# A change to a kernel

A Trainium2 kernel in raw Bass. Each change is traced through the code before it is run; then its result is given, and at the end why.

## The inputs

From the reference program:

~~~python
D_MODEL = 1024
BATCH = 1
SEQ = 256
DEPTH = 1
D_MIX = D_MODEL
N_MIXERS = 4
GROUP_W = D_MIX // N_MIXERS
HEAD_DIM = 64
N_HEADS_GROUP = GROUP_W // HEAD_DIM
QK_SCALE = HEAD_DIM ** -0.5
POOL_WINDOWS = (2, 4, 8, 16)
POOL_CH = GROUP_W // len(POOL_WINDOWS)
MAX_WINDOW = 16
RWKV_DECAY_LORA = 64
RWKV_A_LORA = 64
RWKV_GATE_LORA = 128
RWKV_COLS = 3 * GROUP_W + RWKV_DECAY_LORA + RWKV_A_LORA + RWKV_GATE_LORA
RWKV_GN_EPS = 64e-5
GLA_GATE_LORA = 16
GLA_GATE_TAU = 16.0
GLA_COLS = 4 * GROUP_W + GLA_GATE_LORA
CHUNK = 64
D_IN = GROUP_W + 4 * GROUP_W + RWKV_COLS + GLA_COLS
D_FF = 2816
NORM_EPS = 1e-6
GATE_FLOOR = 1e-30
DEPTH_2 = 2
GRID_W = 64
NA_HEADS = 16
NA_HEAD_DIM = D_MODEL // NA_HEADS
NA_WIN_H = 8
NA_WIN_W = 16
MLA_HEADS = 16
MLA_Q_LORA = D_MODEL // 4
MLA_KV_LORA = D_MODEL // 8
MLA_NOPE = 64
MLA_ROPE = 32
MLA_V = 64
ROPE_THETA = 10000.0
Q_BLOCK = 128
FFN_DIM = 2816
N_EXPERTS = 8
TOP_K = 2
EXPERT_DIM = 1792
_drawn_inputs = setup_inputs
def setup_inputs(seed=0):
    out = dict(first_inputs(seed))
    for name, value in second_inputs(seed + 1).items():
        if name != "x":
            out[name + "_2"] = value
    return out
def setup_inputs(seed=0):
    import zlib
    import numpy as np
    out = dict(_drawn_inputs(seed))
    spreads = {}
    factors = {'pool_b': 6.183,
     'rwkv_k_k': 3.78,
     'rwkv_ln_b': 8.0,
     'na_rpb_2': 4.934,
     'mla_q_norm_2': 8.0,
     'mla_kv_norm_2': 8.0,
     'final_norm_2': 5.563}
    for name, (base, spread) in spreads.items():
        noise = np.random.default_rng([zlib.crc32(name.encode()), seed]).standard_normal(out[name].shape)
        drawn = base * np.exp(spread * noise) if base else spread * noise
        out[name] = __import__('jax').numpy.asarray(drawn.astype(out[name].dtype))
    for name, factor in factors.items():
        out[name] = (out[name] * factor).astype(out[name].dtype)
    return out
~~~

## The kernel

This version passes the check below. Parts that the changes do not touch are left out, as marked.

~~~python
from itertools import zip_longest
from contextlib import ExitStack
import numpy as np
import concourse.bass as bass
from concourse import mybir
F32 = mybir.dt.float32
F32R = mybir.dt.float32r
BF16 = mybir.dt.bfloat16
U32 = mybir.dt.uint32
ALU = mybir.AluOpType
ACT = mybir.ActivationFunctionType
AX_X = mybir.AxisListType.X
P = 128
T = 256
D = 1024
KT = D // P
NB = T // P
CW = 256
CHUNK = KT * CW
# ... lines 20 to 26 left out
HD = 64
# ... lines 28 to 33 left out
ADA_T = 3
ADA_UNITS = 2 * 6 * D // (ADA_T * P)
MODS = 6 * KT
AH = 16
GRID = 64
ROWS = T // GRID
WIN_H, WIN_W = 8, 16
QL, ROPE, QH = 256, 32, 96
EPS = 1e-6
# ... lines 43 to 56 left out
def shape_constants():
# ... lines 58 to 62 left out
    r, u = np.arange(P)[:, None] % RCHUNK, np.arange(RCHUNK)[None, :]
    main["steps"] = np.concatenate([r < u, r <= u], axis=1)
# ... lines 65 to 69 left out
    main["inner1T"] = (r // 2 == u // 2) & (r % 2 == 1) & (u % 2 == 0)
    main["rest"] = np.zeros((P, P))
    main["chunkkeep"] = np.broadcast_to((np.arange(T) % RCHUNK != 0)[None, :], (P, T))
    j = GRID - 1 - np.arange(P)[:, None] % GRID
    k, first = np.arange(T)[None, :] % GRID, np.clip(j - WIN_W // 2, 0, GRID - WIN_W)
    attn = {"window": np.where((k >= first) & (k < first + WIN_W), 0.0, NEG)}
    n = ROPE // 4
    inv = (np.float32(10000.0) ** (-np.arange(n, dtype=np.float32) / np.float32(n))).astype(np.float32)
# ... lines 78 to 93 stand in the diff
    def pack(parts):
        at, where = 0, {}
        for name, a in parts.items():
            where[name] = (at, a.shape[1])
            at += a.shape[1]
        return np.ascontiguousarray(np.concatenate([a.astype(np.float32) for a in parts.values()], 1)), where
    return pack(main), pack(attn)
class Lane:
# ... lines 102 to 105 left out
    def wait(self, *marks):
        for m in marks:
            if m is None:
                continue
            sem, value = m
            if value > 0 and self.seen.get(sem.name, 0) < value:
                self.seen[sem.name] = value
                self.queue.append(lambda e, s=sem, v=value: e.wait_ge(s, v))
    def step(self, make, *after):
        self.wait(*after)
        self.n += 1
        self.queue.append(lambda e: make(e).then_inc(self.sem, 1))
        return self.mark()
# ... lines 119 to 128 left out
def build_program(nc, a, out):
    (_, MAIN), (_, ATT) = shape_constants()
    stack = ExitStack()
    with stack:
        def sb(name, shape, dt=F32, ctx=stack):
            return ctx.enter_context(nc.sbuf_tensor("sb_" + name, shape, dt))
        def sem(name):
            return stack.enter_context(nc.semaphore(name))
        bank = [stack.enter_context(nc.psum_tensor(f"bank{i}", [P, 512], F32)) for i in range(8)]
# ... lines 138 to 149 left out
        rstd = sb("rstd", [P, 2, T])
# ... lines 151 to 165 left out
        spare = ada_raw[:, :, :].rearrange("p k n -> p (k n)")
# ... lines 167 to 172 left out
        ident, ones = C("ident"), C("ones")
        def dma(lane, dst, src, name, *after):
            s = sem("in_" + name)
            lane.wait(*after)
            lane.queue.append(lambda e: e.dma_start(dst, src).then_inc(s, 16))
            return (s, 16)
# ... lines 179 to 181 left out
        def meet():
            release()
            for l in (pe, act, dve, pool):
                l.wait(*scratch_free[0])
# ... lines 186 to 191 left out
        turn = [0]
# ... lines 193 to 202 left out
        act.wait(*m_eps)
        for l in (pe, dve, pool):
            l.wait(got_main)
# ... lines 206 to 208 left out
        def high(e, s, n):
            e.wait_ge(s_raw[s], 16 * n + 16)
            e.wait_ge(s_used[s], n + 1)
            e.activation(whi[s][:, :], raw[s][:, :], ACT.Copy).then_inc(s_hi[s], 1)
# ... lines 213 to 215 left out
        def fetch(src):
            if split_ahead and src is not None and split_ahead[0][2] is src:
                s, nth, _ = split_ahead.pop(0)
# ... lines 219 to 239 left out
        def ahead_apart(src):
# ... lines 241 to 248 left out
            def high_half(i):
                if i == 0:
                    def run(e):
                        e.wait_ge(s_raw[s], 16 * nth + 16)
                        e.wait_ge(s_used[s], nth + 1)
                        e.activation(whi[s][:, 0:half], raw[s][:, 0:half], ACT.Copy).then_inc(s_piece, 1)
                else:
                    def run(e):
                        e.activation(whi[s][:, half:], raw[s][:, half:], ACT.Copy).then_inc(s_hi[s], 1)
# ... lines 258 to 271 left out
        def product(e, dst, w, x_parts, first, last, skip=False):
# ... lines 273 to 288 left out
        def inv_root(dst, src, scale, eps, *after):
            bias = epss[:, 0:1] if eps == EPS else epss[:, 1:2]
            m = act.step(lambda e: e.activation(dst, src, ACT.Sqrt, bias=bias, scale=scale), *after)
            return dve.step(lambda e: e.reciprocal(dst, dst), m)
        def split_pair(k, *after):
            mh = act.step(lambda e: e.activation(xhi[:, k:k + 2, :], xn[:, k:k + 2, :], ACT.Copy), *after)
            ml = dve.step(lambda e: e.tensor_tensor(xlo[:, k:k + 2, :], xn[:, k:k + 2, :], xhi[:, k:k + 2, :],
# ... lines 296 to 305 left out
        s_turned, s_xn, s_high, s_low = (sem("xn_" + n) for n in ("turned", "scaled", "high", "low"))
# ... lines 307 to 319 left out
        def advance(acc, form, row=None, m_row=None, scale_row=None, m_scale=None, end=False):
# ... lines 321 to 329 left out
            def v_add(e, i):
# ... lines 331 to 333 left out
                if form == "half":
                    e.scalar_tensor_tensor(dst, src, 0.5, dst, ALU.mult, ALU.add).then_inc(s_sum, 1)
                elif form == "plain":
                    e.tensor_tensor(dst, src, dst, ALU.add).then_inc(s_sum, 1)
                else:
                    t = (sq if f else rstd)[:, :, :].rearrange("p k t -> p (k t)")
                    if i == 0:
                        e.wait_ge(*m_row)
                    e.tensor_tensor(t, src, row[:, f * 512:(f + 1) * 512], ALU.mult).then_inc(s_scaled, 1)
                    e.wait_ge(s_scaled, g0 + i + 1)
                    e.tensor_tensor(dst, t, dst, ALU.add).then_inc(s_sum, 1)
            def v_part(e, b):
                e.wait_ge(s_sq, 4 * q0 + 2 * b + 1)
                e.tensor_scalar(part[:, b:b + 1], sums[:, b, 0:1], EPS, None, ALU.add).then_inc(s_part, 1)
            def v_inverse(e, b):
# ... lines 349 to 351 left out
                if scale_row is None:
                    e.tensor_scalar(diag(b), ident, root[:, b:b + 1], None, ALU.mult).then_inc(s_diag, 1)
# ... lines 354 to 387 left out
            def a_root(e, b):
                e.wait_ge(s_part, NB * q0 + b + 1)
                e.wait_ge(s_sq, 4 * q0 + 2 * b + 2)
                e.activation(root[:, b:b + 1], sums[:, b, 1:2], ACT.Sqrt, bias=part[:, b:b + 1]).then_inc(s_root, 1)
# ... lines 392 to 406 left out
        def advance_twice(acc, weight, m_weight, y):
# ... lines 408 to 414 left out
            def v_add(e, i):
                b, f = HALVES[i]
                e.wait_ge(*acc[i])
                e.scalar_tensor_tensor(halves(x, b, f), bank[i][:, :], 0.5, halves(x, b, f),
                                       ALU.mult, ALU.add).then_inc(s_sum, 1)
# ... lines 420 to 423 left out
            def v_sums(e, b):
                e.wait_ge(s_sq2, 4 * b + 3)
                e.tensor_scalar(first_root[:, b:b + 1], sums[:, b, 0:1], sums[:, b, 1:2], EPS, ALU.add, ALU.add).then_inc(s_small, 1)
                e.wait_ge(s_small, 4 * b + 1)
                e.tensor_scalar(part[:, b:b + 1], first_root[:, b:b + 1], EPS, sums2[:, b, 0:1], ALU.mult, ALU.add).then_inc(s_small, 1)
            def v_inverse(e, b):
# ... lines 430 to 432 left out
                e.tensor_scalar(diag(b), ident, root[:, b:b + 1], None, ALU.mult).then_inc(s_diag, 1)
# ... lines 434 to 445 left out
            def act_part(e):
                for b in range(NB):
                    for n, (f, ready, z, kept) in enumerate((
# ... lines 449 to 451 left out
                        e.wait_ge(ready, (s0 if z is x else 0) + 2 * b + f + 1)
# ... lines 453 to 458 left out
                    e.activation(root[:, b:b + 1], sums2[:, b, 1:2], ACT.Sqrt, bias=part[:, b:b + 1]).then_inc(s_both, 1)
# ... lines 460 to 467 left out
        def spread(added, gain, shift, keep, act_at=(), dve_at=(), src=None):
# ... lines 469 to 485 left out
            def act_alone(e):
                for i in range(2):
                    e.wait_ge(s_turned, t0 + i + 1)
                    for k in (i, i + 4):
                        e.activation(xn[:, k, :], tile(k), ACT.Identity, scale=gain(k), bias=shift(k)).then_inc(s_half_act, 1)
            def dve_alone(e):
                for i in range(2):
                    e.wait_ge(s_turned, t0 + i + 3)
                    for k in (i + 2, i + 6):
                        e.tensor_scalar(xn[:, k, :], tile(k), gain(k), shift(k), ALU.mult, ALU.add).then_inc(s_half_dve, 1)
# ... lines 496 to 534 left out
        s_ada_raw, s_ada, s_cact = sem("ada_landed"), sem("ada_summed"), sem("condition_ready")
# ... lines 536 to 538 left out
        def ffn(w, n, ada_first, ada_n, parts, following, ada_after=None, weight=None, rolled=False, prelude=None, halved=None,
# ... lines 540 to 567 left out
            def sp_ada(e, j):
                if ada_first + j:
                    e.wait_ge(s_ada, ada_first + j)
                e.dma_start(ada_raw[:, :, :], a["ada"][ada_first + j]).then_inc(s_ada_raw, 16)
            def a_hhi(e, j):
# ... lines 573 to 575 left out
                e.activation(hbuf(j)[0][:, :, :], h[:, :, :], ACT.Copy).then_inc(s_hhi, 1)
# ... lines 577 to 597 left out
            def v_ada(e, j, tiles):
# ... lines 599 to 603 left out
                for i in tiles:
# ... lines 605 to 607 left out
                    if i == ADA_T - 1:
                        l.then_inc(s_ada, 1)
# ... lines 610 to 780 left out
        def linear(chunks, evac, parts, following, between=None, begin=ahead):
# ... lines 782 to 804 left out
            for c, (_, form) in enumerate(chunks):
                s, nth = got[c]
                slots.append(s)
                pe.wait((s_lo[s], nth + 2), marks[c - 3] if c >= 3 else None)
# ... lines 809 to 825 left out
        def project(chunks, parts, following, order=range(4), between=None):
            acc0 = tally["acc"]
            tally["acc"] += 3
            def run(e, s, nth, c, kk):
                end = c == len(order) - 1
                if kk == 0:
                    e.wait_ge(s_lo[s], nth + 2)
                    if end:
                        e.wait_ge(*parts[2 * order[c] + 1])
                e.wait_ge(*parts[2 * order[c] + kk])
                for n, i in by_bank[4 * kk:4 * kk + 4] if end else by_row[4 * kk:4 * kk + 4]:
# ... lines 837 to 840 left out
                    last = end and n == 1
# ... lines 842 to 868 left out
        def fork(flag, m_flag, fits, general):
            lanes = (sp, act, dve, pe, pool)
            for l in lanes:
                l.wait(m_flag)
# ... lines 873 to 897 left out
        def gate_rows(layer, first_dst, second_dst, *free):
            s_put, s_got = sem(f"gates_stored{layer}"), [sem(f"gate_row{layer}_{i}") for i in range(2)]
            sp.wait(m_mod[layer], *free)
            def run(e):
# ... lines 902 to 905 left out
                for i, dst in enumerate((first_dst, second_dst)):
                    row = gate_store[layer, i]
                    e.dma_start(dst, bass.AP(tensor=row.tensor, offset=row.offset, ap=[[0, P], [1, D]])).then_inc(s_got[i], 16)
            sp.plain(run)
            return [(s, 16) for s in s_got]
        env = dict(locals())
# ... lines 912 to 921 left out
        turn[0], uses[0] = 1, 1
# ... lines 923 to 925 left out
        def open_high(e, i):
            if i == 0:
                e.wait_ge(s_half[0], 16)
                e.activation(whi[0][:, 0:HALF], raw[0][:, 0:HALF], ACT.Copy).then_inc(s_half[1], 1)
            else:
                e.wait_ge(s_raw[0], 16)
                e.activation(whi[0][:, HALF:], raw[0][:, HALF:], ACT.Copy).then_inc(s_hi[0], 1)
# ... lines 933 to 948 left out
        def load_condition(e):
            row = a["rows"][2:3, :]
            e.dma_start(cact[:, :], bass.AP(tensor=row.tensor, offset=row.offset, ap=[[0, P], [1, D]])).then_inc(got_c, 16)
# ... lines 952 to 958 left out
        for l in (pe, act, dve, pool):
            l.wait(got_cst)
# ... lines 961 to 969 left out
        def take_mod(layer, pieces):
# ... lines 971 to 976 left out
            act.wait(mt)
            dve.wait(mt)
# ... lines 979 to 985 left out
        dve.wait((s_final_x, 4))
        acc, m_row = neighbourhood(env, early, m)
        m = norm(acc, "row", M(0, 4), M(0, 3), True, row=spare[:, 0:D], m_row=m_row)
        s_kept = sem("second_gate_kept")
        def keep_row(e, m=m):
            e.wait_ge(*m[-1])
            e.activation(flat_xn[:, 0:D], spare[:, D:2 * D], ACT.Copy).then_inc(s_kept, 1)
# ... lines 993 to 996 left out
        acc, m_row, m_row2 = latent(env, m)
        m = norm(acc, "row", M(1, 4), M(1, 3), "alone", row=spare[:, 0:D], m_row=m_row)
        (A_, na, _), (B_, nb, _) = split_ahead
# ... lines 1000 to 1002 left out
        with ExitStack() as ctx:
            row = spare[:, 2 * D:3 * D]
            R = router(env, ctx, m_row2, m)
            def dense():
                comb, mc = combination(env, R)
                act.wait(R["low"], (R["gathered"][1], 4))
                dve.wait(R["low"])
                parts = split_xn(m)
                for l in (pe, dve):
                    l.wait(mc)
# ... lines 1013 to 1031 left out
def token_mixer(env, m_in):
    a, sb, bank, pe, act, dve, pool = (env[n] for n in ("a", "sb", "bank", "pe", "act", "dve", "pool"))
    C, V, ident, ones, dma, meet = (env[n] for n in ("C", "V", "ident", "ones", "dma", "meet"))
    linear, square_sum, inv_root, rstd, y = (env[n] for n in ("linear", "square_sum", "inv_root", "rstd", "xn"))
    with ExitStack() as outer:
# ... lines 1037 to 1067 left out
        spare = env["ada_raw"][:, :, :].rearrange("p k n -> p (k n)")
# ... lines 1069 to 1085 left out
        pool.wait(m_zero[-1])
        pe.wait(w_lora[3], w_lora[4])
        dve.wait(m_unit)
# ... lines 1089 to 1146 left out
        def gated_attention(bufs, banks, q, k, g, v_id, dst, gate_scale, m_g, m_q, m_k):
# ... lines 1148 to 1155 left out
            last = len(levels) - 1
# ... lines 1157 to 1167 left out
            def decay(n):
                e_, qz = ex[n % 2], qd[n % 2].rearrange("p k t -> p (k t)")
                lo, hi, _ = parts_of(n)
# ... lines 1171 to 1173 left out
            def pairs(n):
# ... lines 1175 to 1211 left out
            for n in range(last + 1):
                if n == 1:
                    dve.wait(m_zero[1])
# ... lines 1215 to 1236 left out
        hq, hf, hi_, hg = (p[:, 2 * i:2 * i + 2, :] for i in (1, 2, 3, 4))
        gq, gk, gv, gg = (p[:, 18 + 2 * i:20 + 2 * i, :] for i in range(4))
        def hgrn():
# ... lines 1240 to 1255 left out
            near, m2 = ln_small(gate[:, :, :], tmp[:, :, :], m1)
            yield
            yield
            m2 = AC(gate[:, :, :], gate[:, :, :], ACT.Ln, m2)
# ... lines 1260 to 1263 left out
        def gla():
# ... lines 1265 to 1272 left out
            for i in range(GT):
                m2 = TS(dve, gate2[:, i, :], bank[2][:, i * T:(i + 1) * T], V("gla_b", i), None, ALU.add, None, m1)
# ... lines 1275 to 1281 left out
        def recurrence():
# ... lines 1283 to 1297 left out
            pe.wait(held[8], m_sums, *w_lora)
# ... lines 1299 to 1319 left out
            pe.wait(m7)
# ... lines 1321 to 1330 left out
            m2 = TS(dve, heads[:, 0, :], heads[:, 0, :], 1e-12, None, ALU.max, None, lent["roots"])
            m2 = dve.step(lambda e: e.reciprocal(heads[:, 0, :], heads[:, 0, :]), m2)
# ... lines 1333 to 1336 left out
            m2 = head_spread(heads[:, 0, :], bank[2][:, :], m2, lent["done"])
# ... lines 1338 to 1364 left out
        order = (0, 1, 3, 2)
# ... lines 1366 to 1373 left out
        for _ in zip_longest(*streams):
            pass
        gat.close()
        with ExitStack() as c3:
# ... lines 1378 to 1384 left out
            spare = env["ada_raw"][:, :, :].rearrange("p k n -> p (k n)")
# ... lines 1386 to 1402 left out
            def tile_stages(ti):
# ... lines 1404 to 1416 left out
                both = lambda c, hs: qr[hs, :, ti, chunk(c)]
                m1 = each(bb_, 2 * HD, lambda c, hs: bp[hs, ti, chunk(c)], both, mbp, mkd, mrd, *free)
                m2 = each(bc_, HD, lambda c, hs: kkd[hs, ti, chunk(c)], lambda c, hs: bp[hs, ti, chunk(c)])
# ... lines 1420 to 1431 left out
                for w in (2, 4, 8, 16, 32):
                    mx = each(ba, HD, lambda c, hs: lv[hs, c, :], lambda c, hs: inv[hs, c, :], ml, m_i, m_akt)
                    if w < 32:
                        ml = TT(pool, lv, abt, level(f"inner{2 * w}"), ALU.mult, mx, m_abt)
                    mx = AC(xx, n4(ba), ACT.Copy, mx)
# ... lines 1437 to 1454 left out
                for c in range(NCH - 1):
                    for hs in halves:
# ... lines 1457 to 1460 left out
                        m2 = MM(o2, bct[hs, ti, c, :], yy[hs, 2 * c + 1, :], False, True)
# ... lines 1462 to 1488 left out
            def others():
# ... lines 1490 to 1494 left out
                for i in range(GT):
                    m2 = STT(tmp[:, i, :], r[:, i, :], V("rwkv_r_k", i), k[:, i, :], ALU.mult, ALU.mult, mk)
# ... lines 1497 to 1542 left out
                m2 = AC(gate[:, :, :], gq, ACT.Square, mbc, mkc)
# ... lines 1544 to 1580 left out
            def group_norm():
# ... lines 1582 to 1593 left out
                for i in range(GT):
                    m = STT(oo[:, i, :], oo[:, i, :], V("rwkv_ln_b", i), r[:, i, :], ALU.add, ALU.add, m, outs["bonus"])
# ... lines 1596 to 1599 left out
                outs["mean"] = MM(b_o[:, i * T:(i + 1) * T], C("headsum"), oo[:, i, :], True, True,
                                  outs[0], outs[1], outs["apart"])
            env["sp"].wait(outs["bands"])
            chain = group_norm()
            next(chain)
            acc = env["project"](w_out, parts, env["first"]["ffn2"], order, chain)
        env["release"]()
    return acc
# ... lines 1608 to 1614 stand in the diff
    blocks = lambda at: late[:, at:at + NB * T].rearrange("p (b t) -> p b t", b=NB)
    s = [env["h"][:, :, :], env["sil"][:, :, :], blocks(0), blocks(NB * T)]
    pt = [env["rstd"][:, :, :], blocks(2 * NB * T)]
    spread = [late[:, 3 * NB * T + i * T:3 * NB * T + (i + 1) * T] for i in range(2)]
    mx = sb(f"mx_{tag}", [P, AH, 4], ctx=ctx)
# ... lines 1620 to 1625 stand in the diff
            m_score[i] = pe.step(lambda e, i=i, q=q: e.matmul(part(i, q), *scores(i, q), start=True, stop=True),
                                 *m_ready(i), m_sread.get(i - 2))
    def largest(i):
        if bias is None:
            src = bank[i % 2][:, :].rearrange("p (q t) -> p q t", q=NB)
            m_max[i] = dve.step(lambda e: e.reduce_max(mx[:, i, 0:2], src, AX_X, negate=True), m_score[i])
            return
        for q in range(NB):
            m_max[i] = m_sread[i] = dve.step(lambda e, q=q: e.tensor_tensor_reduce(
                s[i % 4][:, q, :], part(i, q), bias[:, q, i, :], -1.0, 3e38, ALU.add, ALU.min,
                mx[:, i, q:q + 1]), m_score[i], m_tr.get(i - 4))
    def exponential(i):
        for q in range(NB):
            m_exp[i] = act.step(lambda e, q=q: e.activation(
                s[i % 4][:, q, :], s[i % 4][:, q, :] if bias is not None else part(i, q), ACT.Exp,
                bias=mx[:, i, q:q + 1], scale=-1.0 if bias is not None else 1.0, accum_out=mx[:, i, 2 + q:3 + q]),
# ... lines 1642 to 1644 left out
    def inverse(n):
        at = 2 * n
        m_rec[n] = dve.step(lambda e: e.reciprocal(mx[:, at:at + 2, 2:4], mx[:, at:at + 2, 2:4]), m_exp[at], m_exp[at + 1])
    def transposed(n):
        for i in both(n):
            bk = bank[2 + i % 2]
            for kb in range(NB):
                for q in range(NB):
                    m = pe.step(lambda e, kb=kb, q=q, bk=bk, i=i: e.transpose(
                        bk[:, kb * T + q * P:kb * T + (q + 1) * P], s[i % 4][:, q, kb * P:(kb + 1) * P], ident),
                        m_exp[i], m_pt.get(i - 2))
            m_tr[i] = m
    def inverse_rows(n):
# ... lines 1658 to 1665 stand in the diff
            m_pt[i] = act.step(lambda e: e.activation(pt[0], src, ACT.Copy), m_tr[i], m_pv.get(i // 2 - 1))
# ... lines 1667 to 1681 stand in the diff
    parts = []
    for n in range(pairs + 2):
        now, last, before = n < pairs, 1 <= n <= pairs, n >= 2
        if now:
            score(n)
# ... lines 1687 to 1692 stand in the diff
            weigh(n - 2)
            scaled(n - 2)
        if last:
            transposed(n - 1)
            inverse_rows(n - 1)
            kept(2 * n - 2)
            kept(2 * n - 1)
        if now:
            exponential(2 * n + 1)
        if last:
            spread_rows(n - 1)
        if before and n % 2:
            at = n - 3
            parts += env["split_pair"](at, m_out[at], m_out[at + 1])
    return parts
def neighbourhood(env, early, m_in):
    a, sb, bank, act, dve, pool = (env[n] for n in ("a", "sb", "bank", "act", "dve", "pool"))
    dma, meet, linear = (env[n] for n in ("dma", "meet", "linear"))
    assert ROWS <= WIN_H
    (_, _), (_, att) = shape_constants()
    with ExitStack() as ctx:
# ... lines 1714 to 1717 left out
        bias = sb("na_bias", [P, NB, AH, ROWS, GRID], ctx=ctx)
# ... lines 1719 to 1729 left out
        at = att["window"][0]
# ... lines 1731 to 1752 left out
        m1 = linear([(w, "channels") for w in ch["na_qk"]] + [(w, "tokens") for w in ch["na_v"]],
                    lambda c, b, m: evac_qk(c, b, m) if c < 8 else evac_v(c - 8, b, m), m_in, ch["na_o"][:2])
        meet()
        def scores(i, qb):
            hp = i % 2 * HD
            return q[hp:hp + HD, i // 2, qb * P:(qb + 1) * P], k[hp:hp + HD, i // 2, :]
        spare = env["spare"]
        m_row, m_row2 = env["gate_rows"](0, spare[:, 0:D], spare[:, D:2 * D], *env["scratch_free"][0])
        m = attend(env, ctx, "na", scores, lambda i, kb: v[:, kb, i * HD:(i + 1) * HD], flat,
                   lambda i: [*m1, m_b[2 + i // 8, i % 8 // 2]],
                   lambda z: backwards(z.rearrange("p (r c) -> p r c", c=GRID)))
        env["release"]()
    return env["project"](ch["na_o"], m, env["first"]["ffn3"]), m_row2
def latent(env, m_in):
    a, sb, bank, pe, act, dve, pool = (env[n] for n in ("a", "sb", "bank", "pe", "act", "dve", "pool"))
    dma, meet, linear, V, y = (env[n] for n in ("dma", "meet", "linear", "V", "xn"))
    square_sum, inv_root, rstd = (env[n] for n in ("square_sum", "inv_root", "rstd"))
    (_, _), (_, att) = shape_constants()
    with ExitStack() as ctx:
# ... lines 1772 to 1790 stand in the diff
                    m = pe.step(lambda e, n_=n_, k_=k_: e.matmul(
                        o, wd[:, k_, at:at + n], y[:, k_, :], start=n_ == 0, stop=n_ == KT - 1), gd, m_in[k_])
                return m
            down(bank[4][:, 0:T], 0, P)
            m_q = down(bank[4][:, T:2 * T], P, P)
            m_kv = down(bank[5][:, 0:T], 2 * P, P)
            ms_q = square_sum(lambda k_: bank[4][:, k_ * T:(k_ + 1) * T], 2, bank[3][:, 0:T], m_q)
            m_kr = down(bank[6][0:ROPE, 0:T], 3 * P, ROPE)
        mr = inv_root(rstd[:, 0, :], bank[3][:, 0:T], 1.0 / QL, EPS, ms_q)
        for i in range(2):
            m_cq = dve.step(lambda e, i=i: e.scalar_tensor_tensor(lat[:, i, :], bank[4][:, i * T:(i + 1) * T],
                                                                  V("mla_q_norm_2", i), rstd[:, 0, :],
                                                                  ALU.mult, ALU.mult), mr)
        ms = square_sum(lambda k_: bank[5][:, 0:T], 1, bank[7][:, 0:T], m_kv, ms_q)
        m_krc = dve.step(lambda e: e.tensor_copy(kr[0:ROPE, :], bank[6][0:ROPE, 0:T]), m_kr, m_cq)
        mr = inv_root(rstd[:, 1, :], bank[7][:, 0:T], 1.0 / P, EPS, ms)
        m_ckv = dve.step(lambda e: e.scalar_tensor_tensor(lat[:, 2, :], bank[5][:, 0:T], V("mla_kv_norm_2"),
                                                          rstd[:, 1, :], ALU.mult, ALU.mult), mr)
        q = sb("mla_q", [P, AH, T], ctx=ctx)
        k = sb("mla_k", [P, AH, T], ctx=ctx)
        for l in (act, dve, pool):
            l.wait(m_kr)
        m = None
# ... lines 1814 to 1865 stand in the diff
    a, sb, sem, bank, pe, act, dve, pool = (env[n] for n in ("a", "sb", "sem", "bank", "pe", "act", "dve", "pool"))
    dma, C, ident, ones, xn, xhi, xlo = (env[n] for n in ("dma", "C", "ident", "ones", "xn", "xhi", "xlo"))
    E = EXPERTS
    marks = env["scratch_free"][0]
    pick = sb("pick", [P, NB, 4, SLOTS], F32R, ctx=ctx)
    gt = sb("rgt", [P, NB, E, E], ctx=ctx)
    eq = sb("req", [P, NB, E, E], ctx=ctx)
    wr = sb("wr", [P, KT, E], ctx=ctx)
# ... lines 1874 to 1878 left out
    LOGITS, POS, TOTAL = bank[4][:, 0:NB * E], bank[4][:, 32:32 + NB * E], bank[1][:, 0:E]
# ... lines 1880 to 1883 left out
    plain = [env[n][:, :, :].rearrange("p k t -> p (k t)") for n in ("h", "sil", "sq", "rstd")]
# ... lines 1885 to 1889 left out
    def pe_route(e):
# ... lines 1891 to 1901 left out
        before = C("triangle")
# ... lines 1903 to 1909 left out
        e.matmul(TOTAL, ones, tk[:, 1, :], start=False, stop=True).then_inc(r_total, 1)
# ... lines 1911 to 1927 left out
    def act_route(e):
# ... lines 1929 to 1931 left out
        for i, (b, q) in enumerate(TURNS):
            e.wait_ge(r_turned, i + 1)
            e.activation(xt[0][:, b, q * 512:(q + 1) * 512], bank[i][:, :], ACT.Copy).then_inc(r_high, 1)
            e.activation(plain[i], bank[i][:, :], ACT.Copy).then_inc(r_plain, 1)
# ... lines 1936 to 1947 left out
    m2 = TT(eq[:, :, :, :], other, own, ALU.is_equal, m)
    m = dve.step(lambda e: e.reduce_max(st[:, :], src, AX_X))
    dve.wait(m)
    dve.plain(lambda e: e.tensor_tensor(pr[:, :, :], src, wide(st), ALU.subtract).then_inc(r_less, 1))
    m1 = TT(gt[:, :, :, :], other, own, ALU.is_gt)
    m2 = TT(eq[:, :, :, :], eq[:, :, :, :], first, ALU.mult, m2)
    m = TT(gt[:, :, :, :], gt[:, :, :, :], eq[:, :, :, :], ALU.add, m1, m2)
    m = dve.step(lambda e: e.reduce_sum(eq[:, :, 0, :], gt[:, :, :, :], AX_X), m)
    dve.wait(m)
# ... lines 1957 to 1971 left out
    dve.wait((r_high, 1))
    dve.plain(lambda e: v_low(e, 0))
    m2 = TT(pos[:, :, :], POS.rearrange("p (b e) -> p b e", b=NB), tk[:, :, :], ALU.mult, (r_pos, 1))
    dve.wait(m2)
    dve.plain(lambda e: picks(e, (0, 1)))
    m1 = dve.step(lambda e: e.reduce_max(full[:, 0:1], TOTAL, AX_X), (r_total, 1))
    m1 = dve.step(lambda e: e.tensor_scalar(full[:, 1:2], full[:, 0:1], float(SLOTS), None, ALU.is_gt), m1)
    dve.wait(m1)
    dve.plain(lambda e: e.tensor_copy(flag[:, :], full[0:1, 1:2]).then_inc(r_flag, 1))
    for i in range(1, 4):
        dve.wait((r_high, i + 1))
        dve.plain(lambda e, i=i: v_low(e, i))
# ... lines 1984 to 1986 left out
def combination(env, R):
    bank, pe, dve, ident = (env[n] for n in ("bank", "pe", "dve", "ident"))
    comb = env["late"][:, 0:EXPERTS * T].rearrange("p (e t) -> p e t", e=EXPERTS)
    for i in range(EXPERTS):
        bk = bank[6 + i // 2 % 2]
# ... lines 1992 to 2000 left out
def dispatched(env, ctx, R, row, m_row):
    a, sb, bank, pe, act, dve, sp = (env[n] for n in ("a", "sb", "bank", "pe", "act", "dve", "sp"))
    sem, ident, x, xn, spare = (env[n] for n in ("sem", "ident", "x", "xn", "spare"))
# ... lines 2004 to 2007 left out
    EU, UNITS, PAIRS = EXPERT_UNITS, EXPERTS * EXPERT_UNITS, EXPERTS // 2
    (A_, na, _), (B_, nb, _) = env["split_ahead"]
# ... lines 2010 to 2016 left out
    keys = sb("keys", [P, T], F32R, ctx=ctx)
    share = R["share"]
    order = [(0, 0), (0, 1)]
# ... lines 2020 to 2032 left out
    n_silu, n_mult, n_ht, n_hhi, n_hlo = (sem("moe_" + n) for n in ("silu", "mult", "turned", "high", "low"))
# ... lines 2034 to 2043 left out
    def load(e, c):
# ... lines 2045 to 2048 left out
        e.dma_start(ring[(c - 2) % NR], w[order[c]]).then_inc(s_ring[(c - 2) % NR], 16)
# ... lines 2050 to 2052 left out
    def high(e, c):
        if c < LAST:
# ... lines 2055 to 2059 left out
            e.activation(highs[c % 4][:, :], ring[(c - 2) % NR], ACT.Copy).then_inc(m_hi, 1)
# ... lines 2061 to 2096 left out
    def p_down(e, j, ks=(0, 1)):
# ... lines 2098 to 2104 left out
        for k, f in steps:
            parts = (hhi2[:, j % 2, k * P:(k + 1) * P], hlo2[:, j % 2, k * P:(k + 1) * P])
            cols = slice(k * D + f * 512, k * D + (f + 1) * 512)
            last = u == EU - 1 and k == 1
# ... lines 2109 to 2139 left out
    def a_keys(e, ex):
# ... lines 2141 to 2144 left out
        e.activation(share[:, :], KEYS[:, T:T + 1], ACT.Copy).then_inc(n_keys, 1)
# ... lines 2146 to 2166 left out
    def a_hhi(e, j):
# ... lines 2168 to 2170 left out
        e.activation(hhi2[:, j % 2, :], HT[:, 0:2 * P], ACT.Copy).then_inc(n_hhi, 1)
# ... lines 2172 to 2181 left out
    def a_slots(e, pp, r):
        e.wait_ge(n_gath, 4 * (pp - 1) + r + 1)
        for part, count in ((0, n_xhi), (1, n_xlo)):
            src = bank[5 + part][:, :].rearrange("p (k e t) -> p e k t", k=2, e=2)
            at = 2 * pp % 3
            if at < 2:
                e.activation(xg[part][:, at:at + 2, 2 * r:2 * r + 2, :], src, ACT.Copy).then_inc(count, 1)
            else:
                e.activation(xg[part][:, 2, 2 * r:2 * r + 2, :], src[:, 0], ACT.Copy)
                e.activation(xg[part][:, 0, 2 * r:2 * r + 2, :], src[:, 1], ACT.Copy).then_inc(count, 1)
# ... lines 2192 to 2205 left out
    def a_yhi(e, ex):
        for f in range(2):
# ... lines 2208 to 2210 left out
            e.activation(yhi[:, f * 512:(f + 1) * 512], y32[f], ACT.Copy).then_inc(n_yhi, 1)
# ... lines 2212 to 2216 left out
    def v_add(e, ex, pieces):
        for i in pieces:
# ... lines 2219 to 2221 left out
            e.tensor_tensor(xs, SC(ex, i)[:, :], xs, ALU.add).then_inc(n_add, 1)
# ... lines 2223 to 2226 left out
    def sp_moe(e):
# ... lines 2228 to 2233 left out
        e.dma_start(spare[:, 0:D], bass.AP(tensor=fr.tensor, offset=fr.offset, ap=[[0, P], [1, D]])).then_inc(s_final, 16)
    def act_moe(e):
        for r in range(4):
            dst, src = first_slots(r, 0)
            e.wait_ge(r_ghi, r + 1)
            e.activation(dst, src, ACT.Copy).then_inc(n_xhi, 1)
# ... lines 2240 to 2314 left out
    sp.wait(*env["scratch_free"][0], R["high"], R["plain"])
    act.wait(R["tables"])
    dve.wait(m_row)
    pe.wait(R["low"])
# ... lines 2319 to 2323 left out
def pool_bands():
    s, t = np.arange(T)[:, None], np.arange(T)[None, :]
# ... lines 2326 to 2330 left out
    return np.concatenate(bands, axis=1)
def column_chunks(w):
    return w.reshape(KT, P, -1, CW).transpose(2, 1, 0, 3).reshape(-1, P, CHUNK)
def row_chunks(w):
    return w.reshape(-1, 2, P, D).transpose(0, 2, 1, 3).reshape(-1, P, CHUNK)
def ffn_chunks(w_in, w_out):
    f = w_out.shape[0]
# ... lines 2338 to 2344 stand in the diff
    both = both.reshape(-1, P, 2, CHUNK).transpose(0, 2, 1, 3)
    return np.concatenate([both, row_chunks(w_out)[:, None]], axis=1)
def bias_tiles(rpb):
    wide = np.pad(rpb, ((0, 0), (0, 0), (GRID - WIN_W, GRID - WIN_W)))
    q, k = np.arange(P), np.arange(GRID)
    rows = np.arange(ROWS)
    qrow = 2 * np.arange(NB)[None, :] + q[:, None] // GRID
    qcol = GRID - 1 - q % GRID
# ... lines 2353 to 2356 left out
def layout(inp):
    g = {k: np.asarray(v) for k, v in inp.items()}
    (main, _), (att, _) = shape_constants()
# ... lines 2360 to 2363 left out
    ada = g["w_ada_2"].transpose(0, 2, 1).reshape(ADA_UNITS, ADA_T, P, D).transpose(0, 2, 1, 3)
    moe_in, moe_out = g["moe_w_gu_2"][0], g["moe_w_down_2"][0]
    return {
        "x": tiles(g["x"][0]), "vec": vec, "rows": np.stack([g["norm_final"], g["final_norm_2"], g["c_2"][0]]), "cst": main, "att": att,
# ... lines 2368 to 2370 left out
        "moe": np.concatenate([pair_chunks(moe_in[e], moe_out[e]) for e in range(EXPERTS)]),
        "ada": ada,
        "w_in": column_chunks(w_in[:, :MIX_TILES * P]), "w_in_ga": tiles(w_in[:, MIX_TILES * P:]),
        "w_out": row_chunks(g["w_out"][0]),
        "rwkv_w2": g["rwkv_w2"][0], "rwkv_a2": g["rwkv_a2"][0], "rwkv_g2": g["rwkv_g2"][0],
        "gla_w2": g["gla_w2"][0], "pool_w": g["pool_w"][0],
        "na_qk": column_chunks(qkv[:, :2 * D]), "na_v": column_chunks(qkv[:, 2 * D:]),
# ... lines 2378 to 2384 stand in the diff
def kernel(**inputs):
    import concourse.bacc as bacc
    from concourse.bass_utils import run_bass_kernel_spmd
    nc = bacc.Bacc("TRN2", target_bir_lowering=False, num_devices=1)
    arrays = {"in_" + k: np.ascontiguousarray(v) for k, v in layout(inputs).items()}
    aps = {k[3:]: nc.dram_tensor(k, v.shape, mybir.dt.from_np(v.dtype), kind="ExternalInput").ap()
           for k, v in arrays.items()}
    out = nc.dram_tensor("out", (P, NB, D), F32, kind="ExternalOutput").ap()
# ... lines 2393 to 2395 left out
    return np.ascontiguousarray(got.transpose(1, 0, 2).reshape(1, T, D))
~~~

## The check

Each version is built for the chip and then run in the instruction-level simulator with its race detector on. The run must end, and the outputs must be finite and agree with the reference within bounds. A version can fail by a data race, a semaphore race, a deadlock, NaN or inf, wrong values, a read of memory that it has not written, or a refusal by the build. The simulator fills memory that was never written with NaN and refuses most reads of bytes that still belong to an earlier tile.

## Change 1, to the kernel above

~~~diff
--- before.py
+++ after.py
@@ -78,16 +78,18 @@
     pos = np.arange(T)
     ang = np.concatenate([(pos // GRID).astype(np.float32)[:, None] * inv,
                           (pos % GRID).astype(np.float32)[:, None] * inv], axis=-1).astype(np.float32)
-    cos, sin, both = (np.ones((P, T)) for _ in range(3))
+    cos, sin, both = np.ones((P, T)), np.ones((P, T)), np.ones((2, P, T))
     swap = np.arange(ROPE) ^ 1
     sign = np.where(np.arange(ROPE) % 2 == 0, -1.0, 1.0)
-    for at in (HD, QH):
+    for at in range(0, P, ROPE):
         cos[at:at + ROPE] = np.repeat(np.cos(ang), 2, axis=1).T
         sin[at:at + ROPE] = np.repeat(np.sin(ang), 2, axis=1).T
-    both[HD:QH], both[QH:] = cos[HD:QH], sign[:, None] * sin[QH:]
+    for odd, at in enumerate((HD, 0)):
+        both[odd, at:at + ROPE], both[odd, at + ROPE:at + HD] = cos[0:ROPE], sign[:, None] * sin[0:ROPE]
+    both = np.concatenate(list(both), axis=1)
     place, placeturn = np.zeros((P, P)), np.zeros((P, P))
     for i in range(ROPE):
-        for at in (HD, QH):
+        for at in range(0, P, ROPE):
             place[i, at + i] = 1.0
             placeturn[swap[i], at + i] = sign[i]
     attn |= {"turned": both * np.float32(QH) ** -0.5, "cos": cos, "sin": sin, "place": place, "placeturn": placeturn}
@@ -1608,7 +1610,7 @@
 def backwards(ap):
     step, n = ap.ap[-1]
     return bass.AP(tensor=ap.tensor, offset=ap.offset + step * (n - 1), ap=[*ap.ap[:-1], [-step, n]])
-def attend(env, ctx, tag, scores, values, bias, m_ready, order=None):
+def attend(env, ctx, tag, scores, values, bias, m_ready, order=None, prepare=None):
     sb, bank, pe, act, dve = (env[n] for n in ("sb", "bank", "pe", "act", "dve"))
     ident, y, late = env["ident"], env["xn"], env["late"]
     pairs = AH // 2
@@ -1620,6 +1622,8 @@
     m_score, m_max, m_exp, m_sread, m_tr, m_pt, m_rec, m_bc, m_spread, m_pv, m_out = ({} for _ in range(11))
     both = lambda n: (2 * n, 2 * n + 1)
     part = lambda i, q: bank[i % 2][:, q * T:(q + 1) * T]
+    turn = lambda b, n: bank[b + n % 2][:, 0:T] if prepare is None else bank[b][:, n % 2 * T:(n % 2 + 1) * T]
+    back = 2 if prepare is None else 1
     def score(n):
         turns = [(i, q) for q in range(NB) for i in both(n)] if bias is not None else [(i, q) for i in both(n) for q in range(NB)]
         for i, q in turns:
@@ -1658,8 +1662,8 @@
         for q in range(NB):
             for i in both(n):
                 m_bc[n] = pe.step(lambda e, q=q, i=i: e.matmul(
-                    bank[6 + n % 2][i % 2 * HD:(i % 2 + 1) * HD, q * P:(q + 1) * P],
-                    mx[:, i, 2 + q:3 + q].broadcast_to([P, HD]), ident, start=True, stop=True), m_rec[n], m_spread.get(n - 2))
+                    turn(6, n)[i % 2 * HD:(i % 2 + 1) * HD, q * P:(q + 1) * P],
+                    mx[:, i, 2 + q:3 + q].broadcast_to([P, HD]), ident, start=True, stop=True), m_rec[n], m_spread.get(n - back))
     def kept(i):
         src = bank[2 + i % 2][:, :].rearrange("p (k q) -> p k q", k=NB)
         if i % 2 == 0:
@@ -1667,15 +1671,15 @@
         else:
             m_pt[i] = dve.step(lambda e: e.tensor_copy(pt[1], src), m_tr[i], m_pv.get(i // 2 - 1))
     def spread_rows(n):
-        m_spread[n] = act.step(lambda e: e.activation(spread[n % 2], bank[6 + n % 2][:, 0:T], ACT.Copy), m_bc[n], m_out.get(n - 2))
+        m_spread[n] = act.step(lambda e: e.activation(spread[n % 2], turn(6, n), ACT.Copy), m_bc[n], m_out.get(n - 2))
     def weigh(n):
         for kb in range(NB):
             for i in both(n):
                 m_pv[n] = pe.step(lambda e, kb=kb, i=i: e.matmul(
-                    bank[4 + n % 2][i % 2 * HD:(i % 2 + 1) * HD, 0:T], values(i, kb), pt[i % 2][:, kb, :],
-                    start=kb == 0, stop=kb == NB - 1), m_pt[i], m_out.get(n - 2))
+                    turn(4, n)[i % 2 * HD:(i % 2 + 1) * HD, :], values(i, kb), pt[i % 2][:, kb, :],
+                    start=kb == 0, stop=kb == NB - 1), m_pt[i], m_out.get(n - back))
     def scaled(n):
-        dst, a, b = y[:, n, :], spread[n % 2], bank[4 + n % 2][:, 0:T]
+        dst, a, b = y[:, n, :], spread[n % 2], turn(4, n)
         if order is not None:
             dst, a, b = order(dst), *(z.rearrange("p (r c) -> p r c", c=GRID) for z in (a, b))
         m_out[n] = dve.step(lambda e: e.tensor_tensor(dst, b, a, ALU.mult), m_spread[n], m_pv[n])
@@ -1687,6 +1691,8 @@
             largest(2 * n)
             largest(2 * n + 1)
             exponential(2 * n)
+        if prepare is not None and n + 2 < pairs:
+            prepare(n + 2)
         if last:
             inverse(n - 1)
         if before:
@@ -1772,19 +1778,24 @@
         marks = env["scratch_free"][0]
         spare = env["spare"]
         lat = sb("lat", [P, 3, T], ctx=ctx)
-        kr = rstd[:, 0, :]
+        kr = sb("mla_kr", [P, T], ctx=ctx)[:, :]
+        turned = sb("mla_turned", [P, 2 * T], ctx=ctx)
         v = sb("mla_v", [P, NB, D], ctx=ctx)
         wuq = sb("wuq", [P, 2, AH * P], ctx=ctx)
-        wukv, tab, tab0 = spare[:, 0:2 * D], spare[:, 2 * D:3 * D], att["turned"][0]
+        tab0 = att["cos"][0]
+        tabs = 2 * T + 2 * P
+        wukv, tab = spare[:, 0:2 * D], spare[:, 2 * D:2 * D + tabs]
         def A(name, p0=0, p1=P):
             at, w = att[name]
             return tab[p0:p1, at - tab0:at - tab0 + w]
-        rp = slice(HD, P)
+        rp = (slice(HD, P), slice(0, HD))
+        np_ = (slice(0, HD), slice(HD, P))
         with ExitStack() as c1:
             wd = sb("wd", [P, KT, QL + P + ROPE], ctx=c1)
             gd = dma(pool, wd[:, :, :], a["mla_down"], "down", *marks)
             got_q = dma(pool, wuq[:, :, :], a["mla_uq"], "uq")
-            got_tab = dma(pool, tab, a["att"][:, tab0:tab0 + D], "tab", (env["s_ada"], ADA_UNITS))
+            got_tab = dma(pool, tab, a["att"][:, tab0:tab0 + tabs], "tab", (env["s_ada"], ADA_UNITS))
+            got_turned = dma(pool, turned[:, :], a["att"][:, tab0 - 2 * T:tab0], "turned")
             got_kv = dma(pool, wukv, a["mla_ukv"], "ukv")
             def down(o, at, n):
                 for n_, k_ in enumerate((0, 4, 2, 6, 1, 5, 3, 7)):
@@ -1814,52 +1825,51 @@
         for i, name in enumerate(("place", "placeturn")):
             m = pe.step(lambda e, i=i, name=name: e.matmul(bank[6][:, i * T:(i + 1) * T], A(name, 0, ROPE), kr[0:ROPE, :],
                                                            start=True, stop=True), got_tab, m_krc)
-        m1 = dve.step(lambda e: e.tensor_tensor(kr[rp, :], bank[6][rp, 0:T], A("cos", HD), ALU.mult), m, got_tab)
-        m2 = dve.step(lambda e: e.tensor_tensor(k[rp, 0, :], bank[6][rp, T:2 * T], A("sin", HD), ALU.mult), m)
-        m_krot = dve.step(lambda e: e.tensor_tensor(kr[rp, :], kr[rp, :], k[rp, 0, :], ALU.add), m1, m2)
-        vcols = wukv.rearrange("p (h n) -> p h n", n=2 * HD)
-        m_krs, m_qs, m_ks = {}, {}, {}
-        def queries(i):
-            qb = bank[2 + i % 2]
+        m1 = dve.step(lambda e: e.tensor_tensor(kr, bank[6][:, 0:T], A("cos"), ALU.mult), m, got_tab)
+        m2 = dve.step(lambda e: e.tensor_tensor(k[:, 0, :], bank[6][:, T:2 * T], A("sin"), ALU.mult), m)
+        m_krot = dve.step(lambda e: e.tensor_tensor(kr, kr, k[:, 0, :], ALU.add), m1, m2)
+        m_krs, m_qs, m_ks, m_q_turns = {}, {}, {}, []
+        def queries(i, qb, *after):
             for j in range(2):
                 hh = 2 * i + j
                 for kt in range(2):
                     m = pe.step(lambda e, hh=hh, j=j, kt=kt: e.matmul(
                         qb[:, j * T:(j + 1) * T], wuq[:, kt, hh * P:(hh + 1) * P], lat[:, kt, :],
-                        start=kt == 0, stop=kt == 1), got_q, m_cq, m_qs.get(i - 2))
+                        start=kt == 0, stop=kt == 1), got_q, m_cq, *after)
             m_qs[i] = dve.step(lambda e: e.tensor_tensor(
                 q[:, 2 * i:2 * i + 2, :], qb[:, :].rearrange("p (h t) -> p h t", h=2),
-                A("turned").rearrange("p (n t) -> p n t", n=1).broadcast_to([P, 2, T]), ALU.mult), m)
+                turned[:, :].rearrange("p (h t) -> p h t", h=2), ALU.mult), m, got_turned)
         def keys(i):
-            kb = bank[i % 2]
+            kb = bank[7][:, i % 2 * T:(i % 2 + 1) * T]
+            m = pe.step(lambda e: e.matmul(kb, wukv[:, i * P:(i + 1) * P], lat[:, 2, :], start=True, stop=True),
+                        m_ckv, got_kv, m_ks.get(i - 1))
             for j in range(2):
-                m = pe.step(lambda e, j=j: e.matmul(kb[0:HD, j * T:(j + 1) * T], vcols[:, 2 * i + j, 0:HD], lat[:, 2, :],
-                                                    start=True, stop=True), m_ckv, m_ks.get(i - 2))
-            m_ks[i] = act.step(lambda e: e.activation(
-                k[0:HD, 2 * i:2 * i + 2, :], kb[0:HD, :].rearrange("p (h t) -> p h t", h=2), ACT.Copy), m)
-            m_krs[i] = pool.step(lambda e: e.tensor_copy(
-                k[rp, 2 * i:2 * i + 2, :], kr[rp, :].rearrange("p (n t) -> p n t", n=1).broadcast_to([HD, 2, T])), m_krot)
+                m_ks[i] = act.step(lambda e, j=j: e.activation(k[np_[j], 2 * i + j, :], kb[np_[j], :], ACT.Copy),
+                                   m, m_krot if i == 0 else None)
+        def prepare(i):
+            queries(i, bank[5], m_qs[i - 1], m_v)
+            keys(i)
+        for i in range(AH):
+            m_krs[i] = pool.step(lambda e, i=i: e.tensor_copy(k[rp[i % 2], i, :], kr[rp[i % 2], :]), m_krot)
         env["exp_table"]()
-        queries(0)
-        queries(1)
+        queries(0, bank[5])
+        queries(1, bank[2])
         for b in range(NB):
             for hf in range(2):
-                bk = bank[4 + 2 * b + hf]
+                bk = bank[(0, 1, 3, 4)[2 * b + hf]]
                 m = pe.step(lambda e, b=b, hf=hf, bk=bk: e.matmul(
-                    bk[:, :], lat[:, 2, b * P:(b + 1) * P], vcols[:, 8 * hf:8 * hf + 8, HD:2 * HD],
-                    start=True, stop=True), got_kv, m_ckv, m_krot)
+                    bk[:, :], lat[:, 2, b * P:(b + 1) * P], wukv[:, D + hf * 512:D + (hf + 1) * 512],
+                    start=True, stop=True), got_kv, m_ckv, m_krot, ms_q)
                 m_v = act.step(lambda e, b=b, hf=hf, bk=bk: e.activation(v[:, b, hf * 512:(hf + 1) * 512], bk[:, :],
                                                                          ACT.Copy), m)
-        for i in range(AH // 2):
-            keys(i)
-            if i > 1:
-                queries(i)
-        dve.wait(m_krs[AH // 2 - 1])
-        pool.wait(m_krs[AH // 2 - 1])
-        m_row, m_row2 = env["gate_rows"](1, spare[:, 0:D], spare[:, 2 * D:3 * D], m_ks[AH // 2 - 1], m_qs[AH // 2 - 1], m_v)
+        keys(0)
+        keys(1)
+        pool.wait(m_krs[AH - 1])
         m = attend(env, ctx, "mla", lambda i, qb: (q[:, i, qb * P:(qb + 1) * P], k[:, i, :]),
                    lambda i, kb: v[:, kb, i * HD:(i + 1) * HD], None,
-                   lambda i: [m_ks[AH // 2 - 2 + i % 2], m_qs[i // 2], m_krs[i // 2], m_v])
+                   lambda i: [m_ks[i // 2], m_qs[i // 2], m_krs[i], m_v], prepare=prepare)
+        last = AH // 2 - 1
+        m_row, m_row2 = env["gate_rows"](1, spare[:, 0:D], spare[:, 2 * D:3 * D], m_ks[last], m_qs[last], m_v)
         env["release"]()
     return env["project"](env["chunks"]["mla_o"], m, env["first"]["moe"]), m_row, m_row2
 def router(env, ctx, m_row, parts):
@@ -2338,7 +2348,11 @@
     return np.stack([column_chunks(w_in[:, :f]), column_chunks(w_in[:, f:]), row_chunks(w_out)], axis=1)
 def turned_columns(w):
     w = w.reshape(QL, AH, QH)
-    return np.concatenate([w, w[:, :, HD + (np.arange(ROPE) ^ 1)]], axis=2).reshape(QL, AH * P)
+    plain, rope = w[:, :, :HD], np.concatenate([w[:, :, HD:], w[:, :, HD + (np.arange(ROPE) ^ 1)]], axis=2)
+    even, odd = np.concatenate([plain, rope], axis=2), np.concatenate([rope, plain], axis=2)
+    return np.where((np.arange(AH) % 2 == 0)[None, :, None], even, odd).reshape(QL, AH * P)
+def keys_then_values(w):
+    return w.reshape(P, AH, 2, HD).transpose(0, 2, 1, 3).reshape(P, 2 * D)
 def pair_chunks(w_in, w_out):
     f = w_out.shape[0]
     both = np.stack([column_chunks(w_in[:, i * f:(i + 1) * f]).reshape(-1, P, KT, CW) for i in range(2)], axis=3)
@@ -2378,7 +2392,7 @@
         "na_o": row_chunks(g["na_w_o_2"][0]),
         "na_bias": bias_tiles(g["na_rpb_2"][0]),
         "mla_down": tiles(g["mla_w_down_2"][0]), "mla_uq": tiles(turned_columns(g["mla_w_uq_2"][0])),
-        "mla_ukv": g["mla_w_ukv_2"][0], "mla_o": row_chunks(g["mla_w_o_2"][0]),
+        "mla_ukv": keys_then_values(g["mla_w_ukv_2"][0]), "mla_o": row_chunks(g["mla_w_o_2"][0]),
         "bands": pool_bands(),
         "router": tiles(g["moe_w_router_2"][0]),
     }
~~~

### Trace

1. The hunks in order.
   - `shape_constants`: `cos` and `sin` fill all 128 rows. `both` becomes [128, 512], one form for even heads and one for odd. `place` and `placeturn` scatter to four blocks of 32.
   - `attend`: gains `prepare`, `turn` and `back`. With `prepare`, banks 4 and 6 are used by halves, and banks 5 and 7 are freed.
   - `attend` loop: `prepare(n + 2)` follows `exponential(2 * n)`.
   - `latent` setup: `kr` and `turned` become SBUF buffers of 1 KiB and 2 KiB per partition. `tab` shrinks to 768 columns, and `got_turned` is a new semaphore.
   - `latent` rotation: it covers all partitions.
   - `queries`: takes a bank and extra waits; 0 goes to bank 5, 1 to bank 2, the rest to bank 5. `keys` goes to halves of bank 7.
   - V goes to banks 0, 1, 3, 4. `gate_rows` moves after `attend`.
   - Host: `turned_columns` alternates by head parity, and `keys_then_values` puts keys before values.

2. Table offsets. The dict order is turned, cos, sin, place, placeturn. `turned` is 512 wide, so `tab0 - 2 * T` is its start when `tab0` is the start of cos. cos 256 + sin 256 + place 128 + placeturn 128 = 768 = `tabs`. The slices agree.

3. Head layout. Even head: q rows 0-63 plain, 64-95 rope, 96-127 swapped rope. Its `turned` half has `HD` at `odd = 0`: rows 64-95 cos, 96-127 sign·sin, and rows 0-63 remain one. Odd head: rope in 0-31, swapped in 32-63, plain in 64-127; `both[1]` has cos at 0 and sin at 32. Keys: `np_[0]` is 0-63 and `rp[0]` is 64-127, mirrored for odd. Both rope blocks of a k head hold rotated kr, as before. `turned[:, :]` seen as "p (h t)" with h=2 lines up with heads 2i and 2i+1.

4. Key weights. The reshape (P, 16, 2, 64) with axes 0,2,1,3 puts all keys in columns 0-1023. `wukv[:, i * P:(i + 1) * P]` gives head 2i on output partitions 0-63 and 2i+1 on 64-127. `values` columns start at D, with 512 for eight heads. These match `v[:, b, hf * 512:...]`.

5. Rotation. Do the full-height writes of `kr` overwrite its source early? `m1` waits on `m`, the second placement matmul, which read `kr[0:ROPE]` last. Both inputs of `m_krot` start at partition 0. `k[:, 0, :]` serves as scratch; pool copies wait on `m_krot`, and the ACT write for `i == 0` waits on it too. Closed.

6. Bank 5 before the loop. Who still uses it when `queries(0, bank[5])` writes? `m_kv` wrote bank 5 columns 0-255. Its readers are `square_sum(lambda k_: bank[5][:, 0:T], ...)` and the DVE step `m_ckv`, with source `bank[5][:, 0:T]`, after `mr`.
   - DVE queue order: the two `m_cq` steps, `m_krc`, the reciprocal inside `inv_root`, `m_ckv`, then m1, m2, m_krot. Let `m_cq` have value c. Then `m_krc` is c+1, the reciprocal c+2, `m_ckv` c+3.
   - PE queue order after the down projections: the `square_sum` matmul into bank 7, then the two placements waiting on `got_tab, m_krc` (c+1), then `queries(0)` waiting on `got_q, m_cq` (c) and an empty `after`.
   - So PE needs DVE only at c+1 when it starts writing `qb[:, 0:T]` of bank 5, while the read of those bytes is c+3.

7. Could another edge cover c+3? `m_ckv` waits on `mr`, which needs ACT's Sqrt of bank 7 and then DVE's reciprocal; both come after the PE matmul that made `ms`. That edge runs from PE to DVE, and none runs back. `for l in (act, dve, pool): l.wait(m_kr)` omits PE. `got_tab` and `got_q` are DMA marks that do not depend on `m_ckv`. The body of `square_sum` is left out, but its calls precede the creation of `m_ckv`, so it cannot wait on that mark. `exp_table` is called without arguments and its body is not printed; nothing printed makes it hold PE for `m_ckv`. The first PE waits that name it are `got_kv, m_ckv, m_krot, ms_q` in the V matmuls, queued after `queries(0)` and `queries(1)`. The edge is missing.

8. What changed here: `queries(0)` formerly wrote bank 2 and `queries(1)` bank 3. Bank 3's reader is the first `inv_root`, which precedes `m_cq`, so `m_cq` was enough there. In bank 5 it is not. The first query matmul has `start=True`, so the raw kv latent is overwritten in the same bytes. The Trainium skill's PSUM page also says that a TensorE write and a VectorE read on one bank and quadrant must be kept apart by a semaphore, since the hardware does not arbitrate.

9. Other banks.
   - Bank 7: `keys(0)` waits on `m_ckv`, which follows ACT's read of bank 7. `keys(1)` waits on `m_ks[0]`.
   - V: bank 4 was read at `m_cq`, bank 3 before it. The wait on `m_krot` covers both.
   - Bank 6: the loop starts after PE has waited on `m_krot`. `inverse_rows(n)` waits on `m_spread.get(n - 1)`, so ACT has left the other half.
   - Bank 4 in the loop: `weigh(0)` comes after `m_v`, and `weigh(n)` waits on `m_out.get(n - 1)`.
   - Bank 5 in the loop: trip 0 runs `prepare(2)` waiting on `m_qs[1]`, a later DVE mark than `m_qs[0]`. Trip 5 runs `prepare(7)` waiting on `m_qs[6]`. These close, unlike the first use.

10. Progress and lifetime. `score(n)` needs `m_qs[n]`, made at trip n-2, or before the loop for 0 and 1; no cycle appears. `gate_rows` overwrites `spare` only after `m_ks[7]`, `m_qs[7]` and `m_v`; DVE's mark there also follows the cos and sin reads. Space: +3 KiB in this scope; the total cannot be formed from the printed lines.

11. Weighing. Layout, loop banks and the moved stores hold. The fault met first is the bank 5 overwrite by `queries(0)` against DVE's unread `m_ckv` source. It is unordered on every schedule, and the DVE read sits behind an ACT Sqrt and a reciprocal. Wrong latents would follow, but the race detector should report the unordered pair first. The forecast is a data race.

Verdict before the run: it fails with a data race (chance of passing: 7 in 100).

### Result

The version failed with a data race.

~~~text
PsumBankConflict: PSUM bank conflict (core 0): DVE READ(bank5) and the earlier PE WRITE(bank5) both use PSUM bank 5, partitions 0-31, and nothing orders them: the earlier instruction is PE instruction #6345 and engine DVE is only synchronized with PE instructions through #6339.
Prior Instruction I-12707 :  PE Matmult out=[dt.float32@bank5_set+256:[[512, 128], [1, 256]]] in=[dt.float32@sb_lat_set+256:[[768, 128], [1, 256]], dt.float32@sb_wuq_set+2176:[[4096, 128], [1, 128]]] start_tensor_calc=False stop_tensor_calc=True tile_size=(128, 128) tile_position=(0, 0)  update:S[done_pe]++1
Current Instruction I-4636 : DVE TensorScalarPtr wait:S[done_dve]>=280 out=[dt.float32@sb_lat_set+512:[[768, 128], [1, 256]]] in=[dt.float32@bank5_set:[[512, 128], [1, 256]], dt.float32@sb_vec_set+164:[[173, 128], [1, 1]], dt.float32@sb_rstd_set+256:[[512, 128], [1, 256]]] op0=AluOpType.mult reverse0=False op1=AluOpType.mult reverse1=False apply_transpose=False is_tensor_scalar_addr=False is_scalar_tensor_tensor=True is_tensor_tensor_scan=False negate_second_output=False  update:S[done_dve]++1
~~~

## Trying a fix

Steps 6 to 8 found this. DVE I-4636 is `m_ckv`, reading `bank5` columns 0-255; PE I-12707, #6345, is `queries(0)` with `j` and `kt` 1. DVE knows PE only through #6339. PE must wait on `m_ckv`; `queries(0)` accepts it through `*after`.

~~~diff
--- before.py
+++ after.py
@@ -1853,5 +1853,5 @@
             m_krs[i] = pool.step(lambda e, i=i: e.tensor_copy(k[rp[i % 2], i, :], kr[rp[i % 2], :]), m_krot)
         env["exp_table"]()
-        queries(0, bank[5])
+        queries(0, bank[5], m_ckv)
         queries(1, bank[2])
         for b in range(NB):
~~~

`m_ckv` is DVE's last read of the latent in bank 5 and itself follows the squares through `mr`, so all four query matmuls now come after both. `mr` needs only earlier PE work, so no cycle forms. The patch adds no buffer or semaphore. Banks 2, 4, 6 and 7 appear ordered by their printed waits; the remaining risk is a later fault in the moved `gate_rows` or in left-out code. Chance of passing: 87 in 100.

The patched version passed the check.

The run confirms that `queries(0, bank[5], m_ckv)` orders the pair and that no further fault stops the check; the patched version was not run on a chip. The patch cures the fault and keeps every bank choice of the change. It gives up the chance for the first query products to overlap the kv normalisation. PE's queue also holds `queries(1, bank[2])` behind the wait, which bank 2 does not need.

## Why change 1 failed

The rule is both the message's and the Trainium skill's PSUM page: two engines on one bank and quadrant need an order. Before the change, bank 5 was next written by a V matmul that waited on `m_ckv, m_krot`. A chip is exposed too. An overlap raises a collision and can corrupt what the VectorE reads, and an early j = 0 product replaces the latent itself.

The trace in hindsight. The forecast of a data race was right. Steps 6 and 7 decided it, by comparing the DVE marks that PE waits on with the mark of the bank 5 read, and step 8 named what the old bank choice had protected. The figure c+3 in step 6 assumes that the left-out body of `square_sum` adds no DVE step; the order holds either way. Step 7 left `exp_table` open, and the result settles that nothing there ordered the pair. The message names the j = 1 write, in the same bank and beside the bytes read, while step 8 stressed the j = 0 overwrite; both belong to `queries(0)`. The pass of the patched version agrees with steps 2 to 5, 9 and 10, which found no second fault.

To carry over. When a change moves a PSUM product to another bank, list that bank's last readers on each engine and check that the writer is ordered after each of them, by its own wait or through other edges. An earlier mark of the same engine that sufficed for the old bank is not enough when the new bank's last reader comes after it.
